# A change to a kernel

A Trainium2 kernel in raw Bass. Each change is traced through the code before it is run; then its result is given, and at the end why.

## The inputs

From the reference program:

~~~python
D_MODEL = 1024
BATCH = 1
SEQ = 512
DEPTH = 2
MEM_LEN = 256
N_MIXERS = 3
HEAD_DIM = 64
N_MIX_HEADS = 12
MIX_WIDTH = N_MIX_HEADS * HEAD_DIM
N_MEM_HEADS = 4
MEM_WIDTH = N_MEM_HEADS * HEAD_DIM
OUT_WIDTH = MIX_WIDTH + MEM_WIDTH
Q_BLOCK = 128
MLA_Q_RANK = 256
MLA_KV_RANK = 128
MLA_NOPE_DIM = 64
MLA_ROPE_DIM = 32
MLA_QK_DIM = MLA_NOPE_DIM + MLA_ROPE_DIM
MLA_V_DIM = 64
ROPE_THETA = 10000.0
MOBA_BLOCK = 256
MOBA_TOPK = 3
D_FF = 2816
CONV_WIDTH = 3
EPS = 1e-6
POS_OFFSET_MAX = 1024
FOX_IN = 3 * MIX_WIDTH + N_MIX_HEADS + MEM_WIDTH
MLA_IN = MLA_Q_RANK + MLA_KV_RANK + MLA_ROPE_DIM + MEM_WIDTH
MOBA_IN = 3 * MIX_WIDTH + MEM_WIDTH
DEPTH_2 = 1
ATTN_WIDTH = D_MODEL // 2
N_Q_HEADS = ATTN_WIDTH // HEAD_DIM
N_KV_HEADS = N_Q_HEADS // 4
Q_PER_KV = N_Q_HEADS // N_KV_HEADS
WINDOW = 128
BLOCK = 128
CONV_CH = D_MODEL // 4
CONV_WIDTH_2 = 31
MEM_WIDTH_2 = D_MODEL // 4
N_MEM_HEADS_2 = MEM_WIDTH_2 // HEAD_DIM
MIX_WIDTH_2 = ATTN_WIDTH + CONV_CH + MEM_WIDTH_2
def setup_inputs(seed=0):
    out = dict(first_inputs(seed))
    for name, value in second_inputs(seed + 1).items():
        if name != "x":
            out[name + "_2"] = value
    return out
def setup_inputs(seed=0):
    import zlib
    import numpy as np
    out = dict(_drawn_inputs(seed))
    spreads = {}
    factors = {'mem_norm': 8.0,
     'mem_q_gain': 8.0,
     'mem_k_gain': 8.0,
     'fox_q_gain': 4.802,
     'fox_k_gain': 4.248,
     'mla_qa_norm': 8.0,
     'mla_kva_norm': 5.012,
     'mla_q_gain': 8.0,
     'mla_k_gain': 8.0,
     'ffn_conv_b': 5.217,
     'g_ffn1_2': 3.58,
     'g_mix_2': 3.976,
     'g_q_2': 8.0,
     'g_k_2': 8.0,
     'sinks_2': 200.0,
     'b_dw_2': 33.816,
     'g_conv_ln_2': 30.685,
     'b_conv_ln_2': 64.0,
     'g_mem_2': 8.0,
     'g_mq_2': 8.0,
     'g_mk_2': 8.0,
     'g_ffn2_2': 3.858}
    for name, (base, spread) in spreads.items():
        noise = np.random.default_rng([zlib.crc32(name.encode()), seed]).standard_normal(out[name].shape)
        drawn = base * np.exp(spread * noise) if base else spread * noise
        out[name] = jnp.asarray(drawn.astype(out[name].dtype))
    for name, factor in factors.items():
        out[name] = (out[name] * factor).astype(out[name].dtype)
    return out
~~~

## The kernel

This version passes the check below. Parts that the changes do not touch are left out, as marked.

~~~python
from contextlib import ExitStack
import numpy as np
from concourse import mybir
F32 = mybir.dt.float32
F32R = mybir.dt.float32r
BF16 = mybir.dt.bfloat16
I32 = mybir.dt.int32
ALU = mybir.AluOpType
ACT = mybir.ActivationFunctionType
AX = mybir.AxisListType.X
T = 512
MEM = 256
D = 1024
KC = D // 128
# ... lines 15 to 29 left out
BLK_ORDER = (0, 1, 2, 3, 4, 5, 6, 7)
# ... lines 31 to 38 left out
def out_parts(first, late):
    return ([(c, first, late) for c in range(OPEN)] + [(c, late, 8) for c in range(OPEN)]
            + [(c, first, 8) for c in range(OPEN, 8)])
def up_cols(what, g):
    return (384 * g, 384 * g + 128, 384 * g + 256, None) if what == "mla_q" else tuple(range(512 * g, 512 * g + 512, 128))
def weight_plan():
    t = []
    def out(name, layer, col, rows=8, row0=0):
# ... lines 47 to 56 left out
    def wide(name, layer, cols, rows=8):
# ... lines 58 to 60 left out
    def opened(name, layer, order, parts):
        for c, n0, n1 in parts:
            for k in order[n0:n1]:
                t.append((name, layer, 128 * k, 128 * c))
    def rows(n0, n1):
        return [(c, n0, n1) for c in range(8)]
# ... lines 67 to 87 left out
    for what, c in BLK_GROUPS:
        if what == "row":
# ... lines 90 to 96 stand in the diff
          ("f2", 8), ("mq0", 1), ("mq1", 1), ("foxq", 1), ("gq2", 1), ("gmq2", 1), ("mlaq", 1),
          ("mk0", 1), ("mk1", 1), ("foxk", 1), ("gk2", 1), ("gmk2", 1), ("mlak", 1), ("qa", 2), ("kva", 1),
          ("bf", 12), ("db", 2), ("lg", 2), ("lb", 2), ("sink", 8), ("fr", 24), ("gr", 32),
          ("dw", 62), ("cw0", 132), ("cb0", 44), ("cw1", 132), ("cb1", 44)]
def param_plan():
    at, n = {}, 0
    for name, k in PARAMS:
        at[name] = n
# ... lines 105 to 107 left out
    def __init__(self, nc, ctx, clock):
        self.nc, self.ctx, self.sems, self.count, self.value = nc, ctx, {}, {}, {}
        self.clock, self.when = clock, {}
    def mark(self, name, key, sem=None):
        sem = sem or name
        if sem not in self.sems:
# ... lines 114 to 120 left out
    def sem(self, name):
        return self.sems[name]
class Once:
    def __init__(self, eng):
        self.eng, self.seen = eng, {}
    def wait_ge(self, sem, value):
        if self.seen.get(sem, 0) < value:
            self.seen[sem] = value
            self.eng.wait_ge(sem, value)
class Local:
    def __init__(self, sem):
        self.sem, self.n = sem, 0
    def up(self):
        self.n += 1
        return 1
class Slots:
    def __init__(self, n, need):
        self.n, self.at, self.of, self.before, self.need = n, -1, {}, {}, need
        self.freed = [[] for _ in range(n)]
    def take(self, key, freed, slot=None):
        if slot is None:
            self.at = (self.at + 1) % self.n
            slot = self.at
        self.need(self.freed[slot])
        self.of[key], self.before[key] = slot, self.freed[slot]
        self.freed[slot] = freed
        return slot
class Step:
    def __init__(self, kind, key, a):
        self.kind, self.key, self.a = kind, key, a
RAISES = {
# ... lines 152 to 158 stand in the diff
    "evac": ("evac.act",),
# ... lines 160 to 170 left out
    "pmax": ("pmax.dve",),
    "pexp": ("pexp.act",),
# ... lines 173 to 178 stand in the diff
    "pbcast": ("pbcast.pe",),
# ... lines 180 to 207 left out
def program(nc, io):
    with ExitStack() as ctx:
        def sb(name, shape, dt=F32):
            return ctx.enter_context(nc.sbuf_tensor(name, shape, dt))
        def sem(name):
            return ctx.enter_context(nc.semaphore(name))
# ... lines 214 to 218 left out
        SEL = CB[0:76, 384:396]
        EPSC = sb("EPSC", [128, 2])
        NSINK = sb("NSINK", [128, 8])
# ... lines 222 to 231 left out
        IDENT, ONES2 = CONST[:, 0:128], CONST[:, 128:130]
# ... lines 233 to 237 left out
        QR = sb("QR", [128, 5, 16])
# ... lines 239 to 263 left out
        PP = [mb(f"PP{i}", [128, T]) for i in range(4)]
        PT = [mb(f"PT{i}", [128, T]) for i in range(2)]
        tops = []
        YB = [mb(f"YB{i}", [128, 4, 256], F32, own) for i in range(2)]
        QP = [tuple(mb(f"{n}{i}", [128, T], F32R, own) for n in ("FQH", "FQL", "FKH", "FKL")) for i in range(2)]
        VP = [mb(f"VP{i}", [128, 4, 256], F32, own) for i in range(2)]
# ... lines 270 to 272 left out
        YQ = [mb(f"YQ{i}", [128, 16, 96], F32, own) for i in range(2)]
        YK = mb("YK", [128, 16, 96], F32, own)
# ... lines 275 to 280 left out
        BQ, BK = wide_pair("BQ", [128, 4, T]), wide_pair("BK", [128, T])
# ... lines 282 to 293 left out
        PAR = sb("PAR", [128, NPAR])
# ... lines 295 to 301 stand in the diff
        lo, hi = slice(0, 64), slice(64, 128)
        def par(name, i=0, rows=slice(0, 128), n=1):
# ... lines 304 to 306 left out
        done = Signals(nc, ctx, now)
        s_par, s_parb, s_const, s_cb, s_tri = (sem(n) for n in ("s_par", "s_parb", "s_const", "s_cb", "s_tri"))
        s_x = [sem(f"s_x{c}") for c in range(KC)]
# ... lines 310 to 312 left out
        v_in, a_in, g_in = Local(sem("s_dve_in")), Local(sem("s_act_in")), Local(sem("s_pool_in"))
# ... lines 314 to 317 left out
        pend, polls, side, credit, pace, inside, order = [], [], [], [0.0], [0.0], [False], [0]
        def after(n, f):
            order[0] += 1
            pend.append((now[0] + n, order[0], f))
        def when(tokens, f, lag=0):
# ... lines 323 to 353 left out
        def idle():
            if not side or not side_step():
                now[0] += 1
                settle()
            assert now[0] < 1e5
# ... lines 359 to 361 left out
        def ready(tokens, lag=3):
            return all(t in done.value and done.when.get(t, 0) <= now[0] - lag for t in tokens)
        def until(tokens, lag=3):
            while not ready(tokens, lag) and (side or pend or polls):
                idle()
        def need(tokens):
            for t in tokens:
                while t not in done.value:
                    due = [x for x in polls if all(y in done.value for y in x[0])]
                    if due:
                        polls.remove(due[0])
                        due[0][2]()
                    elif pend:
                        first_pending()
                    elif side and not inside[0]:
                        side_step()
                    else:
# ... lines 379 to 385 stand in the diff
            for name in RAISES[kind]:
                done.mark(name, key)
# ... lines 388 to 390 left out
        def pick(n, among):
# ... lines 392 to 397 stand in the diff
            wanted[0] = max(wanted[0], n)
            while splits_at[0] <= min(wanted[0], n_units - 1):
# ... lines 400 to 408 left out
            def __init__(self, name, layer, col, rhs, freed, N=T, row0=0, ks=None):
                self.name, self.layer, self.col, self.rhs, self.N, self.row0 = name, layer, col, rhs, N, row0
                self.ks, self.at = ks or range(len(rhs)), 0
                self.g = dense_at[0]
                dense_at[0] += 1
                self.bank = psum.take(("dense", self.g), freed(self.g), pick(1, ring)[0])
                held.add(self.bank)
# ... lines 416 to 443 left out
            def __init__(self, name, layer, cols, parts, outs, banks, freed):
                self.name, self.layer, self.cols, self.parts, self.outs = name, layer, cols, parts, outs
                self.g = dense_at[0]
                dense_at[0] += 1
                self.banks = [("wide", self.g, b) for b in banks]
                for key in self.banks:
                    psum.take(key, freed(self.g), key[2])
# ... lines 451 to 486 left out
        def dense(name, layer, col, rhs, freed, N=T, row0=0):
# ... lines 488 to 493 left out
        class Norm:
            def __init__(self, name, X, gain, N=T, acc=None, free=None, parts=None):
                self.name, self.X, self.gain, self.N, self.free = name, X, gain, N, free
                self.acc = ACC[:, :] if acc is None else acc
                self.parts = parts or (lambda c: (HNh[:, c, :], HNl[:, c, :]))
                self.out, self.got, self.summed = [], [], False
            def part(self, c, free, lag=0):
# ... lines 501 to 505 left out
                if lag:
                    after(lag, low)
                else:
# ... lines 509 to 518 stand in the diff
                    self.part(c, self.free)
                self.square(c)
            def finish(self, free):
                if not self.out:
                    for c in range(KC):
                        self.part(c, free)
# ... lines 525 to 538 left out
        class Pair:
# ... lines 540 to 548 stand in the diff
        def mem_pairs(m, c0, got, R, g):
# ... lines 550 to 557 stand in the diff
                self.id = n_att[0]
                n_att[0] += 1
            def out(self, chunk):
                return (AOH[:, chunk, :], AOL[:, chunk, :], [("pmix.dve", (self.id, chunk))])
            def last(self, n, signal):
                return (signal, (self.id, n, 3))
            def back(self, n, i, d):
                f = 4 * n + i - d
                return (self.id, f // 4, f % 4) if f >= 0 else None
            def score(self, n, i):
# ... lines 568 to 607 stand in the diff
                if i == 3:
                    need([("precip.dve", jkey)])
                    aux = aux_bank(("pbcast", jkey), [("pspread.act", ckey)])
                    step("pbcast", jkey, S=PSTAT[pstats.of[jkey]], bank=aux)
                    def spread():
                        x = tmp.take(("pmix", ckey), [("pmix.dve", ckey)])
# ... lines 614 to 626 stand in the diff
                free = self.free(job.chunk)
                need(free)
# ... lines 629 to 631 left out
            def run(self):
                scored = turned = None
                flat = [(n, i) for n in range(len(self.jobs)) for i in range(4)]
                for tile in flat + [None, None]:
# ... lines 636 to 644 left out
                    scored, turned = tile, scored
# ... lines 646 to 651 left out
        def row_chunks(name, layer, order, n0, n1, rhs):
# ... lines 653 to 658 stand in the diff
        def projection(name, layer, order, first, late, rhs, norm, att):
            opened = {}
            def fed(d, c):
# ... lines 662 to 668 stand in the diff
                        until([att.last(len(att.jobs) - 1, "pscore.pe")], 0)
                        ring[:] = [0, 1, 2, 3, 4, 5]
                    opened[c] = Group(name, layer, 128 * c, rhs, lambda g, c=c: [("project.dve", (name, layer, c, first))],
                                      ks=order[first:])
                for k in order[n0:n1]:
                    until(rhs[k][2])
                    opened[c].put(1)
# ... lines 676 to 688 stand in the diff
                    cols = ((gate, 128 * c), (up, off + 128 * c))
                    freed = [[("conv.dve", (key, x))] for x in range(2)] if conv else [[("silu.act", key)], [("gated.mul", key)]]
                    opened = [dense(n, layer, col, last.out, f) for (n, col), f in zip(cols, freed)] if first else []
# ... lines 692 to 723 left out
        def wide(norm, name, cols, outs, banks, copies, use, freed=lambda g: [], take=lambda g: (None, []), halves=1, lag=3):
# ... lines 725 to 742 left out
        def up(name, p, parts, copies, take, each):
            g, n0, cols = dense_at[0], tiles_at[0], up_cols(name, p)
            dense_at[0] += 1
            tiles_at[0] += UT * len(parts)
            width, units = 128 * sum(c is not None for c in cols), [n0 // UT + k for k in range(len(parts))]
            for k in range(len(parts)):
                for x, c in enumerate(cols):
                    assert plan[n0 + UT * k + x] == (None if c is None else (name, 0, 128 * k, c))
            split_to(units[-1] + AHEAD)
            for part in parts:
                need(part[2])
            dst, before = take(g)
            def evac(t, bank):
                need(before)
                step("evac", (g, t), copies=copies(dst, t, PS[bank][:, 0:width]), before=before,
                     got=[("dense", (g, t)), ("rnorm.dve", (g_lat, 0))])
                each(g, dst, t)
            for t in range(4):
                bank = pick(1, aux_ring)[0]
                psum.take(("up", g, t), [("evac.act", (g, t))], bank)
                step("up", (g, t), n=n0, parts=parts, t=t, out=PS[bank][:, 0:width])
                done.mark("dense", (g, t), "dense")
                if t == 3:
                    for u in units:
                        done.value["unit", u] = done("dense", (g, t))
                        done.when["unit", u] = now[0]
                    split_to(units[-1] + 1 + AHEAD)
                after(0.3, lambda t=t, bank=bank: evac(t, bank))
                beat(len(parts) * width / T)
            return g
        def take_y(bufs, last):
            def take(g):
                i = ys.take(g, [("qturn.pe", (g, last))])
                return bufs[i], ys.before[g]
            return take
        class Form:
            def __init__(self, squares, roots, scales, rots=()):
                self.squares, self.roots, self.scales, self.rots = squares, roots, scales, rots
# ... lines 781 to 802 left out
        def roots(g, F, h, S, out=None, lag=1.5):
# ... lines 804 to 808 left out
        def unscaled(g, F, got, dsts, h, keep, lag=1.0):
# ... lines 810 to 824 left out
        def heads(g, F, got, dsts, h0=0, h1=None, lags=(2, 2, 3.5, 4, 2.5), S=None):
# ... lines 826 to 843 left out
            def root():
                for h in list(range(len(F.roots)))[part]:
                    roots(g, F, h, S)
                after(lags[2], scale)
# ... lines 848 to 857 left out
        def turn(g, x, got, dst, lag=1):
# ... lines 859 to 889 left out
        norm = Norm("mix0", XT, "mix0", free=[])
# ... lines 891 to 923 left out
        jobs = mem_pairs(0, 0, mq_got, QR[:, 0, :], g_mq0)
# ... lines 925 to 929 left out
        att = Pairs(jobs, fox_free)
# ... lines 931 to 952 left out
        norm = Norm("nf0", XT, "nf0", free=[("dense", g)])
# ... lines 954 to 961 left out
        last, norm = norm, Norm("mix1", XT, "mix1")
# ... lines 963 to 988 left out
        mq_got, (banks, outs) = [("qsplit.dve", (g_mq, c)) for c in range(2)], halved([4, 5])
# ... lines 990 to 999 left out
        jobs = mem_pairs(0, 0, mq_got, QR[:, 1, :], g_mq)
# ... lines 1001 to 1004 left out
        att = Pairs(jobs, mla_free)
# ... lines 1006 to 1058 left out
                def root():
                    roots(g, F, 0, S)
                    after(3, scale)
# ... lines 1062 to 1095 left out
        norm = Norm("nf1", XT, "nf1", free=[att.last(6, "pscore.pe"), ("dense", (gk, 3)), ("dense", g_mq)])
        projection("w_out", 1, OUT_ORDER, 5, 7, rhs, norm, att)
        last, norm = norm, Norm("f1", XT, "f1")
        ffn(1, "ffn_w_up", "ffn_w_up", "ffn_w_down", 1, FF, last, True, 1.0, norm)
        step("tables", 1)
        last, norm = norm, Norm("mix2", XT, "mix2")
# ... lines 1102 to 1151 left out
        def kv_use(g, Y, h):
            if h:
                y = Y.rearrange("p t c -> p (t c)")[:, 0:512].rearrange("p (a d) -> p a d", d=64)
                M = [RT[:, 128 * x:128 * x + 128].rearrange("p (a b) -> p a b", b=16) for x in range(2)]
# ... lines 1156 to 1166 left out
        tiles = [(0, 128, [(0, MCAUS)])] + [(128 * (i - 1), 256, [(0, MPREV), (128, MCAUS)]) for i in range(1, 4)]
        pair_got, mq_got = [[] for _ in range(4)], [[], []]
        jobs = [Pair([(BQ[0][r, n, :], BQ[1][r, n, :]) for r in (lo, hi)], [(BK[0][r, :], BK[1][r, :]) for r in (lo, hi)],
                     VB[:, :, :], tiles, n, pair_got[n], sink=(n, 4 + n), wants=3) for n in range(4)]
# ... lines 1171 to 1180 stand in the diff
        for what, c in BLK_GROUPS:
# ... lines 1182 to 1184 left out
            banks, two = halved([0, 1])
# ... lines 1186 to 1208 left out
            rhs[4 + n] = (AOH[:, 4 + n, :], AOL[:, 4 + n, :], [("lnlow.dve", n)])
# ... lines 1210 to 1216 stand in the diff
            w = Once(pe)
            for s in steps:
# ... lines 1219 to 1223 left out
                    out, n_k = PS[a["bank"]][:, 0:a["N"]], len(a["tiles"])
                    for c, (n, xh, xl, got) in enumerate(a["tiles"]):
# ... lines 1226 to 1274 left out
                    pe.matmul(PS[a["bank"]][:, 0:nm.N], ONES, nm.acc, start=True, stop=True).then_inc(done.sem("total.pe"), 1)
# ... lines 1276 to 1301 left out
                    p.then_inc(done.sem("cum.pe"), 1)
# ... lines 1303 to 1309 stand in the diff
                    if i == 0:
# ... lines 1311 to 1315 left out
                    qs, ks = slice(128 * i, 128 * i + 128), slice(k0, k0 + nk)
# ... lines 1317 to 1328 stand in the diff
                            p = pe.matmul(out[x][:, col:col + 128], IDB, mask, start=False, stop=(m == len(masks) - 1))
# ... lines 1330 to 1341 stand in the diff
                    k0, nk, _ = job.tiles[i]
# ... lines 1343 to 1356 stand in the diff
                        w.wait_ge(*done(*t))
# ... lines 1358 to 1377 left out
        def vector(dve):
            w = Once(dve)
            def stt(*x):
                ins = dve.scalar_tensor_tensor(*x)
                return ins
            for s in steps:
# ... lines 1384 to 1391 left out
                elif k == "plow":
# ... lines 1393 to 1398 left out
                    stt(a["l"], nm.X[:, c, 0:nm.N], par(nm.gain, c), a["h"], ALU.mult,
                        ALU.subtract).then_inc(done.sem("part.dve"), 1)
# ... lines 1401 to 1407 stand in the diff
                        w.wait_ge(*done("feed.dve", (nm.name, c - 1)))
                        dve.tensor_tensor(nm.acc, nm.acc, S[:, 0:nm.N], ALU.add).then_inc(done.sem("feed.dve"), 1)
                elif k == "scale":
# ... lines 1411 to 1413 left out
                    dve.tensor_tensor(ps, ps, nm.acc, ALU.mult).then_inc(done.sem("scale.dve"), 1)
                elif k == "ssum":
# ... lines 1416 to 1418 left out
                    dve.tensor_reduce(a["out"], a["Q"], AX, ALU.add).then_inc(done.sem("ssum.dve"), 1)
# ... lines 1420 to 1444 left out
                    dve.tensor_tensor(a["dst"], a["src"], a["R"], ALU.mult).then_inc(done.sem("tnorm.dve"), 1)
# ... lines 1446 to 1465 left out
                elif k == "cum":
                    r = slice(0, 12)
                    A, B = a["A"][r, :], PS[a["bank"]][r, :]
# ... lines 1469 to 1475 left out
                    stt(A, B, -1.0, c1, ALU.mult, ALU.subtract).then_inc(v_in.sem, v_in.up())
# ... lines 1477 to 1479 left out
                    dve.tensor_copy(CUMB[32:44, :], c2).then_inc(v_in.sem, v_in.up())
                    dve.tensor_tensor(A, A, c2, ALU.subtract).then_inc(v_in.sem, v_in.up())
# ... lines 1482 to 1512 stand in the diff
                        w.wait_ge(*done("pexp.act", a["last"] + (x,)))
                    if a["job"].sink is not None:
                        w.wait_ge(*done("psink.act", key))
                        dve.tensor_tensor(St[:, :, 1, :], St[:, :, 1, :], St[:, :, 2, :],
                                          ALU.add).then_inc(v_in.sem, v_in.up())
                        w.wait_ge(v_in.sem, v_in.n)
                    dve.reciprocal(St[:, :, 3, :], St[:, :, 1, :]).then_inc(done.sem("precip.dve"), 1)
                elif k == "pmul":
                    F = a["F"][:, :]
                    w.wait_ge(*done("pvals.pe", a["last"]))
# ... lines 1523 to 1532 left out
                    dve.tensor_tensor(x, PS[a["bank"]][:, :], x, ALU.add).then_inc(done.sem("project.dve"), 1)
# ... lines 1534 to 1560 left out
                    stt(x, PS[a["bank"]][:, :], a["weight"], x, ALU.mult, ALU.add).then_inc(done.sem("down.dve"), 1)
# ... lines 1562 to 1601 left out
                    dve.tensor_tensor(HX[key][:, 30:30 + T], PS[a["bank"]][:, :], SG[key],
                                      ALU.mult).then_inc(done.sem("glu_b.dve"), 1)
# ... lines 1604 to 1643 left out
        def scalar(act):
# ... lines 1645 to 1647 left out
            for s in steps:
                k, key, a = s.kind, s.key, s.a
                if k == "split":
# ... lines 1651 to 1655 left out
                    act.activation(h[:, :], r[:, :], ACT.Copy).then_inc(done.sem("split.act"), 1)
                elif k == "part":
                    nm, c = a["norm"], a["c"]
                    w.wait_ge(s_par, 16)
                    for t in a["free"]:
                        w.wait_ge(*done(*t))
# ... lines 1662 to 1674 stand in the diff
                    act.activation(nm.acc, PS[a["bank"]][:, 0:nm.N], ACT.Ln, bias=EPSC[:, 0:1],
                                   scale=1.0 / D).then_inc(a_in.sem, a_in.up())
                    w.wait_ge(a_in.sem, a_in.n)
                    act.activation(nm.acc, nm.acc, ACT.Exp, scale=-0.5).then_inc(done.sem("total.act"), 1)
                elif k == "totalc":
                    n = a["norm"].N // 128
                    w.wait_ge(*done("totalc.pe", key))
                    act.activation(a["out"], PS[a["bank"]][:, 0:2 * n].rearrange("p (t x) -> p t x", x=2)[:, :, 0], ACT.Ln,
                                   bias=EPSC[:, 0:1], scale=1.0 / D).then_inc(a_in.sem, a_in.up())
                    w.wait_ge(a_in.sem, a_in.n)
                    act.activation(a["out"], a["out"], ACT.Exp, scale=-0.5).then_inc(done.sem("totalc.act"), 1)
# ... lines 1686 to 1704 left out
                elif k == "qhigh":
# ... lines 1706 to 1709 left out
                    act.activation(a["h"], a["src"], ACT.Copy,
                                   scale=1.0 if a["gain"] is None else a["gain"]).then_inc(done.sem("qsplit.act"), 1)
                elif k == "gate":
# ... lines 1713 to 1716 left out
                    act.activation(L, L, ACT.Exp, scale=-1.0).then_inc(a_in.sem, a_in.up())
# ... lines 1718 to 1735 stand in the diff
                    w.wait_ge(*done("pmix.mul", key))
# ... lines 1737 to 1744 stand in the diff
                    for t in a["before"]:
                        w.wait_ge(*done(*t))
                    w.wait_ge(*done("pbcast.pe", a["jkey"]))
                    act.activation(a["F"][:, :], PS[a["bank"]][:, :], ACT.Copy).then_inc(done.sem("pspread.act"), 1)
                elif k == "conv":
# ... lines 1750 to 1752 left out
                    w.wait_ge(*done("scale.dve", a["g"]))
                    act.activation(CV[cv.of[key]][:, :], PS[a["bank"]][:, :], ACT.Identity,
                                   bias=par(f"cb{a['layer']}", a["idx"]),
                                   scale=par(f"cw{a['layer']}", 3 * a["idx"] + 2)).then_inc(done.sem("conv.act"), 1)
# ... lines 1757 to 1762 left out
                elif k == "gated":
                    G = GF[gf.of[key]]
                    if a["conv"]:
                        A = CV[cv.of[key, 0]]
# ... lines 1767 to 1778 left out
                    act.activation(SG[key], PS[a["bank"]][:, :], ACT.Sigmoid).then_inc(done.sem("glu_a.act"), 1)
# ... lines 1780 to 1817 left out
            pool.tensor_scalar(NSINK[:, :], par("sink", 0, n=8), -1.0, None, ALU.mult).then_inc(s_gain, 1)
# ... lines 1819 to 1878 left out
        def sync(sp):
# ... lines 1880 to 1896 left out
            for s in steps:
# ... lines 1898 to 1902 left out
                    sp.dma_start(RAW[u % NRAW][:, :], io["w"][u]).then_inc(s_raw[u % NRAW], 16)
# ... lines 1904 to 1910 stand in the diff
                    sp.dma_start(io["out"][:, key, :], XT[:, key, :]).then_inc(s_out, 16)
            sp.wait_ge(s_out, 16 * KC)
# ... lines 1913 to 1927 left out
    src = {
        "w_mem_kv": f["w_mem_kv"], "w_mem_kv_2": f["w_mem_kv_2"][0],
        "fox": np.concatenate([fox[:, 2304:2316], pad, fox[:, :2304], fox[:, 2316:]], 1),
        "mla": np.concatenate([mla[:, 416:], kr, kr, kr, kr, mla[:, :384]], 1),
        "mla_q": f["mla_w_q_up"][0], "mla_kv": f["mla_w_kv_up"][0],
        "w_out_2": np.concatenate([o2[0:512].reshape(2, 4, 64, D).transpose(1, 0, 2, 3).reshape(512, D), o2[512:]]),
# ... lines 1934 to 1944 left out
    for i, key in enumerate(plan):
# ... lines 1946 to 1950 left out
    def rows(a):
        return np.concatenate([a, np.zeros(128 - a.size, a.dtype)]).reshape(128, 1)
# ... lines 1953 to 1975 left out
    parts = [p[name] for name, _ in PARAMS]
# ... lines 1977 to 2001 left out
    got = r.results[0]["out_x"]
    return np.ascontiguousarray(got.transpose(1, 0, 2).reshape(D, T).T)[None]
~~~

## The check

Each version is built for the chip and then run in the instruction-level simulator with its race detector on. The run must end, and the outputs must be finite and agree with the reference within bounds. A version can fail by a data race, a semaphore race, a deadlock, NaN or inf, wrong values, a read of memory that it has not written, or a refusal by the build. The simulator fills memory that was never written with NaN and refuses most reads of bytes that still belong to an earlier tile. The race detector takes semaphore waits and drains, with what follows from them, as order. Queue order serves between TensorE's matmuls and transposes, except in the row-tile case below; on another engine it does not order a compute instruction's write after an earlier compute instruction's read, whatever the distance. It also counts as data races, when nothing orders them, two engines on one PSUM bank and 32-partition quadrant, reads included; two matmuls from different row tiles of one tiling mode into one bank and quadrant; and two Pool instructions in which different Q7 cores both read or both write the same 16 partitions, the cores being counted from each operand's start partition. A wait on an engine's compute instruction covers its earlier compute instructions. Most reads of SBUF or PSUM bytes last written under another tensor's name are refused, padding included.

## Change 1, to the kernel above

~~~diff
--- before.py
+++ after.py
@@ -90,7 +90,7 @@
             out("w_in_2", 0, 128 * c)
         else:
             wide("w_in_2", 0, (c, c + 128))
-    opened("w_out_2", 0, BLK_ORDER, rows(0, 2) + out_parts(2, 7))
+    opened("w_out_2", 0, BLK_ORDER, rows(0, 2) + rows(2, 4) + out_parts(4, 7))
     ffn("w_ffn2_gate_2", "w_ffn2_up_2", "w_ffn2_down_2", 0, 0)
     return t
 PARAMS = [("mix0", 8), ("mix1", 8), ("nf0", 8), ("nf1", 8), ("memn", 8), ("f1", 8), ("mix2", 8), ("memn2", 8),
@@ -152,7 +152,8 @@
     "split": ("split.act", "split.dve"),
     "part": ("part.act",),
     "plow": ("part.dve",),
-    "feed": ("feed.act", "feed.dve"),
+    "square": ("square.act",),
+    "feed": ("feed.dve",),
     "total": ("total.pe", "total.act"),
     "totalc": ("totalc.pe", "totalc.act"),
     "scale": ("scale.dve",),
@@ -173,6 +174,7 @@
     "pturn": ("pturn.pe",),
     "pcopya": ("pcopy.dve",),
     "pcopyb": ("pcopy.act",),
+    "pcopy": ("pcopy.act",),
     "pvals": ("pvals.pe",),
     "psink": ("psink.act",),
     "precip": ("precip.dve",),
@@ -295,7 +297,8 @@
         CUMB = sb("CUMB", [128, T], BF16)
         PSTAT = [sb(f"PSTAT{i}", [128, 2, 4, 4]) for i in range(2)]
         GATE = [sb(f"GATE{i}", [128, 4, 12]) for i in range(2)]
-        PS = [ctx.enter_context(nc.psum_tensor(f"PS{i}", [128, T], F32)) for i in range(8)]
+        PSA = ctx.enter_context(nc.psum_tensor("PSA", [128, 8, T], F32))
+        PS = [PSA[:, i, :] for i in range(8)]
         ACCM = [RS[0][:, 0:MEM], RS[0][:, MEM:2 * MEM]]
         TRI = RS[1][:, 0:128]
         CA = [x[:, :] for x in RS]
@@ -379,7 +382,7 @@
                         break
         steps = []
         psum = Slots(8, need)
-        sq, tmp, cv, gf, ys, ss, pstats = (Slots(n, need) for n in (2, 3, 4, 2, 2, 2, 2))
+        sq, tmp, cv, gf, ys, ss, pstats, pp, pt = (Slots(n, need) for n in (2, 3, 4, 2, 2, 2, 2, 4, 2))
         ring, aux_ring, att_ring, held = [0, 1], [7], [2, 3, 4, 5, 7], set()
         def step(kind, key, **a):
             steps.append(Step(kind, key, a))
@@ -392,6 +395,10 @@
             def age(b):
                 return max((done.when.get(t, 0) if t in done.value else 1e9 for t in psum.freed[b]), default=-1)
             return sorted(set(among) - held, key=lambda b: (age(b), b))[:n]
+        def pick_pair(among):
+            order = pick(8, among)
+            pairs = [(b, b + 1) for b in order if b + 1 in order]
+            return min(pairs, key=lambda x: max(order.index(b) for b in x)) if pairs else order[0:2]
         def aux_bank(key, freed):
             return psum.take(key, freed, pick(1, aux_ring)[0])
         def split_to(n):
@@ -509,10 +516,16 @@
                     low()
             def fed(self, c):
                 return ("feed.dve", (self.name, c))
-            def square(self, c):
+            def square(self, c, lag=0):
                 key = ("feed", self.name, c)
                 sq.take(key, [self.fed(c)])
-                step("feed", (self.name, c), norm=self, c=c, got=self.got[c], sq=key)
+                step("square", (self.name, c), norm=self, c=c, got=self.got[c], sq=key)
+                def add():
+                    step("feed", (self.name, c), norm=self, c=c, sq=key)
+                if lag:
+                    after(lag, add)
+                else:
+                    add()
             def feed(self, c, got):
                 self.got.append(got)
                 if self.free is not None:
@@ -540,9 +553,9 @@
             def __init__(self, q, k, v, tiles, chunk, got, cum=None, sink=None, lag=3, wants=0):
                 self.q, self.k, self.v, self.tiles, self.chunk, self.got = q, k, v, tiles, chunk, got
                 self.cum, self.sink, self.lag, self.wants = cum, sink, lag, wants
-                self.roots = None
+                self.roots, self.both = None, False
             def scaled_by(self, R, col, got):
-                self.roots = (lambda i, x: R[:, col(i, x):col(i, x) + 1], got)
+                self.roots = (lambda i: R[:, col(i):col(i) + 2], got)
                 return self
             def ready(self):
                 return len(self.got) >= self.wants and ready(self.got, self.lag)
@@ -550,8 +563,19 @@
             return [Pair([(AOH[r, c0 + c, :], AOL[r, c0 + c, :]) for r in (lo, hi)],
                          [(KMH[r, m, c, :], KML[r, m, c, :]) for r in (lo, hi)],
                          VMEM[:, m, :, 128 * c:128 * c + 128], [(0, MEM, [])] * 4, 6 + c, got[c:c + 1] + kv_got[m]).scaled_by(
-                             R, lambda i, x, c=c: 4 * i + 2 * c + x, [("rnorm.dve", (g, h)) for h in range(2)])
+                             R, lambda i, c=c: 4 * i + 2 * c, [("rnorm.dve", (g, h)) for h in range(2)])
                     for c in range(2)]
+        class Tile:
+            def __init__(self, job, i, key, banks):
+                self.nk, self.key, self.banks, self.P, self.PT = job.tiles[i][1], key, banks, [], []
+                self.narrow = self.nk <= 256
+                self.parts = 1 if self.narrow else 2
+                self.joint = self.narrow and banks[1] == banks[0] + 1
+            def of(self, bufs, at, x):
+                return bufs[at[0]][:, 256 * x:256 * x + self.nk] if self.narrow else bufs[at[x]][:, 0:self.nk]
+            def scores(self, xs):
+                a, b = self.banks
+                return PSA[:, a:b + 1, 0:self.nk] if xs == slice(0, 2) else PS[self.banks[xs.start]][:, 0:self.nk]
         class Pairs:
             def __init__(self, jobs, free):
                 self.jobs, self.free, self.at = jobs, free, {}
@@ -568,40 +592,54 @@
                 job, key, jkey = self.jobs[n], (self.id, n, i), (self.id, n)
                 if i == 0:
                     pstats.take(jkey, [("pbcast.pe", jkey)])
-                self.at[key] = banks = pick(2, att_ring)
-                held.update(banks)
-                for x in range(2):
-                    psum.take(("pscore", key, x), [("pexp.act", key + (x,))], banks[x])
-                step("pscore", key, job=job, i=i, banks=banks)
-                S, tokens, turned = PSTAT[pstats.of[jkey]], pstats.before[jkey], self.back(n, i, 2)
+                self.at[key] = t = Tile(job, i, key, pick_pair(att_ring) if job.tiles[i][1] <= 256 else pick(2, att_ring))
+                held.update(t.banks)
+                for x, b in enumerate(t.banks):
+                    psum.take(("pscore", key, x), [("pexp.act", key + (x,))], b)
+                step("pscore", key, job=job, i=i, t=t)
+                S, tokens = PSTAT[pstats.of[jkey]], pstats.before[jkey]
                 def rest():
                     need(job.roots[1] if job.roots else [])
+                    for xs in ((slice(0, 2),) if t.joint else (slice(0, 1), slice(1, 2))):
+                        step("pmax", key + (xs.start,), job=job, i=i, xs=xs, S=S, tile=key, before=tokens, src=t.scores(xs))
+                    free = []
+                    for n_ in range(t.parts):
+                        t.P.append(pp.take(("pp", key, n_), [("pturn.pe", key + (x,)) for x in range(2) if t.narrow or x == n_]))
+                        free += pp.before["pp", key, n_]
                     for x in range(2):
-                        step("pmax", key + (x,), job=job, i=i, x=x, S=S, tile=key, before=tokens, bank=banks[x])
-                    for x in range(2):
-                        step("pexp", key + (x,), job=job, i=i, x=x, S=S, P=PP[2 * (i % 2) + x], before=tokens,
-                             bank=banks[x], turned=[("pturn.pe", turned + (x,))] if turned else [])
+                        step("pexp", key + (x,), job=job, i=i, x=x, S=S, P=t.of(PP, t.P, x), before=tokens, src=t.scores(slice(x, x + 1)),
+                             turned=free, top=("pmax.dve", key + (0 if t.joint else x,)))
                 after(0.4, rest)
                 return 0.4 + 1.4 * job.tiles[i][1] / 512
             def turn(self, n, i):
                 job, key = self.jobs[n], (self.id, n, i)
                 need([("pexp.act", key + (1,))])
-                banks = self.at[key]
+                t = self.at[key]
+                t.copied = [("pcopy.act", key + (1,))] + ([] if job.both and t.narrow else [("pcopy.dve", key + (0,))])
+                for n_, b in enumerate(t.banks[0:t.parts]):
+                    psum.take(("pturn", key, n_), t.copied if t.narrow else [x for x in t.copied if x[1][-1] == n_], b)
                 for x in range(2):
-                    psum.take(("pturn", key, x), [(("pcopy.dve", "pcopy.act")[x], key + (x,))], banks[x])
-                    step("pturn", key + (x,), job=job, i=i, P=PP[2 * (i % 2) + x], bank=banks[x], x=x)
-                held.difference_update(banks)
-                prev = self.back(n, i, 1)
-                free = [("pvals.pe", prev)] if prev else []
+                    step("pturn", key + (x,), job=job, i=i, P=t.of(PP, t.P, x), out=t.of(PS, t.banks, x), x=x,
+                         before=psum.before["pturn", key, x] if x < t.parts else [])
+                held.difference_update(t.banks)
                 def copies():
                     if i == 3:
                         self.recip(n)
-                    for x in range(2):
-                        step(("pcopya", "pcopyb")[x], key + (x,), job=job, i=i, bank=banks[x], PT=PT[x], free=free)
+                    free = []
+                    for n_ in range(t.parts):
+                        t.PT.append(pt.take(("pt", key, n_), [("pvals.pe", key)]))
+                        free += pt.before["pt", key, n_]
+                    if job.both and t.narrow:
+                        both = lambda bufs, at: bufs[at[0]][:, :].rearrange("p (x k) -> p x k", x=2)[:, :, 0:t.nk]
+                        step("pcopy", key + (1,), src=both(PS, t.banks), dst=both(PT, t.PT), free=free)
+                    else:
+                        for x in range(2):
+                            step(("pcopya", "pcopyb")[x], key + (x,), src=t.of(PS, t.banks, x), dst=t.of(PT, t.PT, x), free=free)
                 after(0.6, copies)
                 return 0.25 * job.tiles[i][1] / 128
             def values(self, n, i):
                 job, key, jkey, ckey = self.jobs[n], (self.id, n, i), (self.id, n), (self.id, self.jobs[n].chunk)
+                t = self.at[key]
                 need([("pcopy.act", key + (1,))])
                 if i == 0:
                     psum.take(("pvals", jkey), [("pmix.mul", ckey)], 6)
@@ -614,13 +652,13 @@
                         step("pspread", ckey, jkey=jkey, bank=aux, F=TMP[x], before=tmp.before["pmix", ckey])
                         after(0.4, lambda: self.mix(n))
                     after(0.3, spread)
-                step("pvals", key, job=job, i=i, jkey=jkey)
+                step("pvals", key, job=job, i=i, jkey=jkey, t=t)
                 return 0.3 * job.tiles[i][1] / 128 + (0.8 if i == 3 else 0)
             def recip(self, n):
                 job, jkey = self.jobs[n], (self.id, n)
                 S = PSTAT[pstats.of[jkey]]
                 if job.sink is not None:
-                    step("psink", jkey, job=job, S=S, last=(self.id, n, 3))
+                    step("psink", jkey, job=job, S=S, last=(self.id, n, 3, 0 if self.at[self.id, n, 3].joint else 1))
                 step("precip", jkey, job=job, S=S, last=(self.id, n, 3))
             def mix(self, n):
                 job, key = self.jobs[n], (self.id, self.jobs[n].chunk)
@@ -653,6 +691,8 @@
             for c in range(KC):
                 for k in order[n0:n1]:
                     until(rhs[k][2], 1)
+                while held >= set(ring):
+                    idle()
                 d = Group(name, layer, 128 * c, rhs, lambda g: [("project.dve", (name, layer, c, n0))], ks=order[n0:n1])
                 d.put(n1 - n0)
                 after(0.5, lambda c=c, d=d: added(name, layer, c, n0, d))
@@ -662,7 +702,6 @@
                 added(name, layer, c, first, d)
                 norm.got.append(("project.dve", (name, layer, c, first)))
                 norm.part(c, norm.free, 1.3)
-                after(8, lambda: norm.square(c))
             for c, n0, n1 in out_parts(first, late):
                 if n0 == first:
                     if c == 2:
@@ -676,13 +715,15 @@
                 if n1 == KC:
                     after(0.5, lambda d=opened[c], c=c: fed(d, c))
             until([("part.dve", (norm.name, KC - 1))], 0)
+            for c in range(KC):
+                after(0.5 + 1.3 * c, lambda c=c: norm.square(c, 1.2))
         def ffn(f, gate, up, down, layer, off, last, conv, weight, norm, between=None):
             ring[:], aux_ring[:] = [0, 1, 2, 3, 4], [5, 6]
             pace[0] = 0.0
             for s in range(2):
                 parts = []
                 for q in range(HALF):
-                    if between and (s, q) == (0, 2):
+                    if between and (s, q) == (0, 8):
                         between()
                     c, key = HALF * s + q, (f, s, q)
                     first = (s, q) == (0, 0)
@@ -1171,10 +1212,12 @@
         roots_of = {what: dense_at[0] + n for n, what in enumerate(BLK_GROUPS)}
         for n, j in enumerate(jobs):
             g = roots_of["q", 512 + 256 * (n // 2)]
-            j.scaled_by(QR[:, 3 + n // 2, :], lambda i, x, n=n: 4 * i + 2 * (n % 2) + x, [("rnorm.dve", (g, h)) for h in range(2)])
+            j.scaled_by(QR[:, 3 + n // 2, :], lambda i, n=n: 4 * i + 2 * (n % 2), [("rnorm.dve", (g, h)) for h in range(2)])
         jobs += mem_pairs(1, 6, [], QR[:, 2, :], roots_of["mq", 1280])
         for c, j in enumerate(jobs[4:]):
             j.got, j.wants = mq_got[c], 4
+        for j in jobs:
+            j.both = True
         att = Pairs(jobs, lambda c: [])
         atts.append(att)
         side.append(att.run())
@@ -1210,7 +1253,8 @@
         norm = Norm("f2", XT, "f2", free=[("dense", g)])
         pace[0] = 1.5
         row_chunks("w_out_2", 0, BLK_ORDER, 0, 2, rhs)
-        projection("w_out_2", 0, BLK_ORDER, 2, 7, rhs, norm, att)
+        row_chunks("w_out_2", 0, BLK_ORDER, 2, 4, rhs)
+        projection("w_out_2", 0, BLK_ORDER, 4, 7, rhs, norm, att)
         ffn(3, "w_ffn2_gate_2", "w_ffn2_up_2", "w_ffn2_down_2", 0, 0, norm, False, 0.5, None)
         assert tiles_at[0] == len(plan)
         def tensor(pe):
@@ -1303,7 +1347,8 @@
                 elif k == "pscore":
                     job, i = a["job"], a["i"]
                     k0, nk, masks = job.tiles[i]
-                    out = [PS[b] for b in a["banks"]]
+                    tile = a["t"]
+                    out = [tile.scores(slice(x, x + 1)) for x in range(2)]
                     for x in range(2):
                         for t in psum.before["pscore", key, x]:
                             w.wait_ge(*done(*t))
@@ -1317,12 +1362,12 @@
                     ends = not masks and job.cum is None
                     for n, (qx, kx) in enumerate(((0, 0), (0, 1), (1, 0))):
                         for x in range(2):
-                            p = pe.matmul(out[x][:, 0:nk], job.q[x][qx][:, qs], job.k[x][kx][:, ks], start=(n == 0),
+                            p = pe.matmul(out[x], job.q[x][qx][:, qs], job.k[x][kx][:, ks], start=(n == 0),
                                           stop=(ends and n == 2))
                     for x in range(2):
                         if job.cum is not None:
                             h = job.cum[x]
-                            p = pe.matmul(out[x][:, 0:nk], SEL[:, h:h + 1].broadcast_to([76, 128]), CUMB[0:76, ks],
+                            p = pe.matmul(out[x], SEL[:, h:h + 1].broadcast_to([76, 128]), CUMB[0:76, ks],
                                           start=False, stop=not masks)
                     for m, (col, mask) in enumerate(masks):
                         for x in range(2):
@@ -1330,12 +1375,12 @@
                     p.then_inc(done.sem("pscore.pe"), 1)
                 elif k == "pturn":
                     nb = a["job"].tiles[a["i"]][1] // 128
-                    for t in psum.before["pturn", key[:3], a["x"]]:
+                    for t in a["before"]:
                         w.wait_ge(*done(*t))
                     w.wait_ge(*done("pexp.act", key))
                     for x in range(nb):
                         c = slice(128 * x, 128 * x + 128)
-                        p = pe.transpose(PS[a["bank"]][:, c], a["P"][:, c], IDENT)
+                        p = pe.transpose(a["out"][:, c], a["P"][:, c], IDENT)
                     p.then_inc(done.sem("pturn.pe"), 1)
                 elif k == "pvals":
                     job, i = a["job"], a["i"]
@@ -1343,14 +1388,15 @@
                     if i == 0:
                         for t in psum.before["pvals", a["jkey"]]:
                             w.wait_ge(*done(*t))
-                    w.wait_ge(*done("pcopy.dve", key + (0,)))
-                    w.wait_ge(*done("pcopy.act", key + (1,)))
+                    tile = a["t"]
+                    for t in tile.copied:
+                        w.wait_ge(*done(*t))
                     nb = nk // 128
                     for j in range(nb):
                         for x in range(2):
                             r = slice(64 * x, 64 * x + 64)
                             p = pe.matmul(PS[6][r, 128 * i:128 * i + 128], job.v[:, k0 // 128 + j, r],
-                                          PT[x][:, 128 * j:128 * j + 128], start=(j == 0), stop=(j == nb - 1))
+                                          tile.of(PT, tile.PT, x)[:, 128 * j:128 * j + 128], start=(j == 0), stop=(j == nb - 1))
                     p.then_inc(done.sem("pvals.pe"), 1)
                 elif k == "pbcast":
                     for t in psum.before["pbcast", key]:
@@ -1401,7 +1447,7 @@
                 elif k == "feed":
                     nm, c = a["norm"], a["c"]
                     S = SQ[sq.of[a["sq"]]]
-                    w.wait_ge(*done("feed.act", key))
+                    w.wait_ge(*done("square.act", key))
                     if c == 0:
                         dve.tensor_copy(nm.acc, S[:, 0:nm.N]).then_inc(done.sem("feed.dve"), 1)
                     else:
@@ -1482,31 +1528,30 @@
                     w.wait_ge(v_in.sem, v_in.n)
                     dve.tensor_copy(CUMB[64:76, :], A).then_inc(done.sem("cum.dve"), 1)
                 elif k == "pmax":
-                    St, i, x, nk = a["S"], a["i"], a["x"], a["job"].tiles[a["i"]][1]
                     for t in a["before"]:
                         w.wait_ge(*done(*t))
                     w.wait_ge(*done("pscore.pe", a["tile"]))
-                    top = St[:, x, 0, i:i + 1]
-                    m = dve.tensor_reduce(top, PS[a["bank"]][:, 0:nk], AX, ALU.max, negate=True)
+                    top = a["S"][:, a["xs"], 0, a["i"]]
+                    m = dve.tensor_reduce(top, a["src"], AX, ALU.max, negate=True)
                     if a["job"].roots:
                         root, got = a["job"].roots
                         m.then_inc(v_in.sem, v_in.up())
                         w.wait_ge(v_in.sem, v_in.n)
                         for t in got:
                             w.wait_ge(*done(*t))
+                        m = dve.tensor_tensor(top, top, root(a["i"])[:, a["xs"]], ALU.mult)
                         if a["job"].sink is not None:
-                            h = a["job"].sink[x]
+                            m.then_inc(v_in.sem, v_in.up())
+                            w.wait_ge(v_in.sem, v_in.n)
                             w.wait_ge(s_gain, 6)
-                            m = stt(top, top, root(i, x), NSINK[:, h:h + 1], ALU.mult, ALU.min)
-                        else:
-                            m = dve.tensor_tensor(top, top, root(i, x), ALU.mult)
+                            h = a["job"].sink[0]
+                            m = dve.tensor_tensor(top, top, NSINK[:, h:h + 5:4][:, a["xs"]], ALU.min)
                     m.then_inc(done.sem("pmax.dve"), 1)
                 elif k == "pcopya":
-                    nk = a["job"].tiles[a["i"]][1]
                     for t in a["free"]:
                         w.wait_ge(*done(*t))
                     w.wait_ge(*done("pturn.pe", key))
-                    dve.tensor_copy(a["PT"][:, 0:nk], PS[a["bank"]][:, 0:nk]).then_inc(done.sem("pcopy.dve"), 1)
+                    dve.tensor_copy(a["dst"], a["src"]).then_inc(done.sem("pcopy.dve"), 1)
                 elif k == "precip":
                     St = a["S"]
                     for x in range(2):
@@ -1662,13 +1707,13 @@
                     w.wait_ge(*done(*a["got"]))
                     act.activation(a["h"], nm.X[:, c, 0:nm.N], ACT.Copy,
                                    scale=par(nm.gain, c)).then_inc(done.sem("part.act"), 1)
-                elif k == "feed":
+                elif k == "square":
                     nm, c = a["norm"], a["c"]
                     for t in sq.before[a["sq"]]:
                         w.wait_ge(*done(*t))
                     w.wait_ge(*done(*a["got"]))
                     act.activation(SQ[sq.of[a["sq"]]][:, 0:nm.N], nm.X[:, c, 0:nm.N],
-                                   ACT.Square).then_inc(done.sem("feed.act"), 1)
+                                   ACT.Square).then_inc(done.sem("square.act"), 1)
                 elif k == "total":
                     nm = a["norm"]
                     w.wait_ge(*done("total.pe", key))
@@ -1718,18 +1763,18 @@
                     w.wait_ge(a_in.sem, a_in.n)
                     act.activation(L, L, ACT.Ln, bias=EPSC[:, 1:2]).then_inc(done.sem("gate.act"), 1)
                 elif k == "pexp":
-                    St, i, x, nk = a["S"], a["i"], a["x"], a["job"].tiles[a["i"]][1]
+                    St, i, x, roots = a["S"], a["i"], a["x"], a["job"].roots
                     for t in a["before"] + a["turned"]:
                         w.wait_ge(*done(*t))
-                    w.wait_ge(*done("pmax.dve", key))
-                    act.activation(a["P"][:, 0:nk], PS[a["bank"]][:, 0:nk], ACT.Exp, bias=St[:, x, 0, i:i + 1],
-                                   scale=a["job"].roots[0](i, x) if a["job"].roots else 1.0, accum_out=St[:, x, 1, i:i + 1]).then_inc(done.sem("pexp.act"), 1)
-                elif k == "pcopyb":
-                    nk = a["job"].tiles[a["i"]][1]
+                    w.wait_ge(*done(*a["top"]))
+                    act.activation(a["P"], a["src"], ACT.Exp, bias=St[:, x, 0, i:i + 1],
+                                   scale=roots[0](i)[:, x:x + 1] if roots else 1.0,
+                                   accum_out=St[:, x, 1, i:i + 1]).then_inc(done.sem("pexp.act"), 1)
+                elif k in ("pcopyb", "pcopy"):
                     for t in a["free"]:
                         w.wait_ge(*done(*t))
                     w.wait_ge(*done("pturn.pe", key))
-                    act.activation(a["PT"][:, 0:nk], PS[a["bank"]][:, 0:nk], ACT.Copy).then_inc(done.sem("pcopy.act"), 1)
+                    act.activation(a["dst"], a["src"], ACT.Copy).then_inc(done.sem("pcopy.act"), 1)
                 elif k == "pmul":
                     for t in a["free"]:
                         w.wait_ge(*done(*t))
@@ -1737,8 +1782,8 @@
                     act.activation(a["h"], a["F"][:, :], ACT.Copy).then_inc(done.sem("pmix.act"), 1)
                 elif k == "psink":
                     St = a["S"]
+                    w.wait_ge(*done("pmax.dve", a["last"]))
                     for x in range(2):
-                        w.wait_ge(*done("pmax.dve", a["last"] + (x,)))
                         z = act.activation(St[:, x, 2, :], St[:, x, 0, :], ACT.Exp, bias=par("sink", a["job"].sink[x]))
                     z.then_inc(done.sem("psink.act"), 1)
                 elif k == "pspread":
@@ -1904,7 +1949,7 @@
                 elif k == "memload":
                     w.wait_ge(*done("part.act", ("mem0", KC - 1)))
                     w.wait_ge(*done("part.dve", ("mem0", KC - 1)))
-                    w.wait_ge(*done("feed.act", ("mem0", KC - 1)))
+                    w.wait_ge(*done("square.act", ("mem0", KC - 1)))
                     sp.dma_start(MT[:, :, :], io["mem"][1]).then_inc(s_mem[1], 16)
                 elif k == "store":
                     w.wait_ge(*done(*a["got"]))
~~~

### Trace

1. Hunks in order.
- Plan: `w_out_2` becomes `rows(0, 2) + rows(2, 4) + out_parts(4, 7)`.
- RAISES: `square.act` split from `feed`; new `pcopy` raising `pcopy.act`.
- PSUM: eight tensors `PS{i}` become `PSA` [128, 8, 512] F32, `PS` being views.
- New slot pools `pp` (4) and `pt` (2); new `pick_pair`.
- `square(c, lag)` emits a `square` step on ACT and a later `feed` step on DVE.
- `Pair.both = False`; roots become two-column slices.
- New `Tile`: a tile with nk <= 256 is narrow and puts both heads in halves of one buffer.
- `score`, `turn`, `values`, `recip`: joint pmax, slot-taken P and PT, turn into one bank if narrow, copies from it.
- `row_chunks` idles while the ring is held; `projection` schedules squares at its end; `between` moves to q = 8.
- Third part: `j.both = True` for its jobs; an extra `row_chunks(..., 2, 4, ...)`.
- Engine code follows: pscore, pturn, pvals, feed, pmax, pcopya, square, pexp, pcopyb/pcopy, psink, memload.

2. Plan against issue order. The plan lists (c, 0..2), then (c, 2..4) for eight c, then `out_parts(4, 7)`. The code calls `row_chunks(..., 0, 2)`, `row_chunks(..., 2, 4)`, `projection(..., 4, 7)`. Tiles of row 2 and row 3 are consumed once. The token `("project.dve", (name, layer, c, n0))` has n0 = 0, 2, 4, all distinct. The orders agree.

3. `PSA` space. 8 x 512 x 4 = 16384 bytes per partition, which is all of PSUM, as the eight banks were. Each `PS[i]` is still one 2 KiB bank. Matmul outputs `tile.scores(slice(x, x + 1))` give `PS[banks[x]][:, 0:nk]`, inside one bank. Nothing is lost here.

4. Joint pmax. `PSA[:, a:b + 1, 0:nk]` is [128, 2, nk], reduced along X to `S[:, 0:2, 0, i]`, [128, 2]. The Trainium skill's advanced-details page says one instruction may read several PSUM banks. The root operand `R[:, col:col + 2]` has col = 4i + 2c, at most 4*3 + 2 + 2 = 16 columns of QR's 16. The sink slice `NSINK[:, h:h + 5:4]` for h = 3 takes columns 3 and 7, which fits `sink=(n, 4 + n)`. Between the reduce, the multiply and the min, each earlier one increments `v_in.sem` and is waited for. Sound.

5. Does pexp wait for the right pmax? `top=("pmax.dve", key + (0 if t.joint else x,))`, and pmax is issued as `key + (xs.start,)`, which is 0 when joint, otherwise 0 and 1. psink's `last` ends in 0 when joint, otherwise 1; the wait on pmax 1 also covers pmax 0. All tokens exist.

6. P slots. For narrow tiles f = 0, 1, 2, 3, 4, `pp` gives slots 0, 1, 2, 3, 0; tile 4's pexp has `turned=free`, holding both pturn tokens of tile 0. A wide tile takes two slots, 0,1 or 2,3, and each part carries its own x. Both pexp steps wait on the whole list. The reuse of PP is ordered.

7. PT slots. `pt` has 2 slots, each freed by `pvals.pe` of its tile. `free` gathers the freed tokens of each slot taken, and all copies wait on them. If `need` finds a pvals step not yet issued, the wait remains in `free`, and pvals sits on PE behind other copies only, not behind this one. No cycle shows in the printed lines.

8. Turn bank for a narrow tile. `of(PS, t.banks, x)` is `bufs[at[0]][:, 256 * x:256 * x + self.nk]`, so with nk = 256 x = 0 writes columns 0:256 of bank banks[0] and x = 1 columns 256:512 of the same bank. With `t.parts` = 1 one take is made, whose `before` holds `pexp.act key + (0,)`; the x = 0 pturn waits for it, and x = 1 waits for `pexp.act key + (1,)`. The write after the score's read is ordered.

9. Who reads that bank next? With `job.both` one ACT `pcopy` with key + (1,) waits for `pturn.pe key + (1,)`, and since a wait covers earlier PE instructions, both turns are complete. One reader, no other engine. That path holds.

10. The other path: narrow but `both` False. Is there such a job? `Pair.__init__` sets `self.both = False`; the only line that sets True is `for j in jobs: j.both = True` in the third part. `jobs = mem_pairs(0, 0, mq_got, QR[:, 0, :], g_mq0)` in the first and `QR[:, 1, :]` in the second build Pairs with tiles `[(0, MEM, [])] * 4`, MEM = 256, so nk = 256 <= 256: narrow. `both` is a new name, so omitted unchanged lines cannot set it. These jobs are narrow with `both` False.

11. Those copies run as `step(("pcopya", "pcopyb")[x], key + (x,), src=t.of(PS, t.banks, x), ...)`. Take tile (id, 0, 0), say with banks (2, 3).
- `pcopya` on DVE: waits `free`, then `pturn.pe key + (0,)`, and reads bank 2, columns 0:256, all 128 partitions.
- `pcopyb` on ACT: waits `free`, then `pturn.pe key + (1,)`, and reads bank 2, columns 256:512, all partitions.

Is either ordered against the other? pcopya has no wait on any ACT token beyond what pturn 0 implies, which is pexp, earlier. pcopyb has no wait on `pcopy.dve`. `free` names only older pvals. Nothing orders them: two engines access one bank and quadrant.

12. Also PE's pturn x = 1 writes bank 2, columns 256:512. Its waits are `before` = [] and `pexp.act key + (1,)`; nothing waits for `pcopy.dve key + (0,)`. pcopya starts after pturn 0 alone, so DVE's read of bank 2 is unordered against PE's write there. The Trainium skill's PSUM page says disjoint columns of one bank and quadrant still collide, reads against reads included.

13. In the earlier form, x = 0 and x = 1 had separate `banks[x]`, and the same waits sufficed. The new shared bank removed that separation on this path only.

14. Remaining places. pvals waits for `tile.copied`, which holds both copy tokens on this path, and for `both` only the ACT one. The square/feed split: feed waits `square.act key`, and square c + 2 waits for feed c through `sq.before`. memload waits `square.act ("mem0", 7)`, which the new step raises. The `while held >= set(ring)` loop ends once a turn releases banks, though lines on idle's side work are partly left out. For `between` at q = 8, HALF stands in lines left out.

15. Weighing. Nothing printed suggests a build refusal or a deadlock before simulation. The unordered pair in steps 11 and 12 occurs in the first memory-attention job of the first layer, on every schedule, since no semaphore connects the two copies. The forecast is a data race reported as a PSUM bank conflict between VectorE and ScalarE, or TensorE, on a narrow tile's turn bank.

Verdict before the run: it fails with a data race (chance of passing: 4 in 100).

### Result

The version failed with a data race.

~~~text
PsumBankConflict: PSUM bank conflict (core 0): DVE READ(PSA) and the earlier PE WRITE(PSA) both use PSUM bank 4, partitions 0-31, and nothing orders them: the earlier instruction is PE instruction #338 and engine DVE is only synchronized with PE instructions through #336.
Prior Instruction I-446 :  PE Matmult out=[dt.float32@PSA_set+2432:[[4096, 128], [1, 128]]] in=[dt.float32@CONST_set:[[130, 128], [1, 128]], dt.float32@PP0_set+384:[[512, 128], [1, 128]]] start_tensor_calc=True stop_tensor_calc=True is_transpose=True tile_size=(128, 128) tile_position=(0, 0)  update:S[s_pturn_pe]++1
Current Instruction I-12807 : DVE TensorCopy wait:S[s_pturn_pe]>=1 out=[dt.float32@PT0_set:[[512, 128], [1, 256]]] in=[dt.float32@PSA_set+2048:[[4096, 128], [1, 256]]]  update:S[s_pcopy_dve]++1
~~~

## Trying a fix

Step 12 found it. Matmult I-446, PE #338, is the x = 1 `pturn` writing bank 4, columns 384:512; `TensorCopy` I-12807 is `pcopya`, reading from 2048 after PE #336, the x = 0 turn. Jobs without `both` need one turn bank per head, which also parts step 11's copies.

~~~diff
--- before.py
+++ after.py
@@ -616,10 +616,12 @@
                 need([("pexp.act", key + (1,))])
                 t = self.at[key]
-                t.copied = [("pcopy.act", key + (1,))] + ([] if job.both and t.narrow else [("pcopy.dve", key + (0,))])
-                for n_, b in enumerate(t.banks[0:t.parts]):
-                    psum.take(("pturn", key, n_), t.copied if t.narrow else [x for x in t.copied if x[1][-1] == n_], b)
+                one = job.both and t.narrow
+                t.copied = [("pcopy.act", key + (1,))] + ([] if one else [("pcopy.dve", key + (0,))])
+                flat = [t.of(PS, t.banks, x) if one else t.scores(slice(x, x + 1)) for x in range(2)]
+                for n_, b in enumerate(t.banks[0:1 if one else 2]):
+                    psum.take(("pturn", key, n_), t.copied if one else [x for x in t.copied if x[1][-1] == n_], b)
                 for x in range(2):
-                    step("pturn", key + (x,), job=job, i=i, P=t.of(PP, t.P, x), out=t.of(PS, t.banks, x), x=x,
-                         before=psum.before["pturn", key, x] if x < t.parts else [])
+                    step("pturn", key + (x,), job=job, i=i, P=t.of(PP, t.P, x), out=flat[x], x=x,
+                         before=psum.before.get(("pturn", key, x), []))
                 held.difference_update(t.banks)
                 def copies():
@@ -635,5 +637,5 @@
                     else:
                         for x in range(2):
-                            step(("pcopya", "pcopyb")[x], key + (x,), src=t.of(PS, t.banks, x), dst=t.of(PT, t.PT, x), free=free)
+                            step(("pcopya", "pcopyb")[x], key + (x,), src=flat[x], dst=t.of(PT, t.PT, x), free=free)
                 after(0.6, copies)
                 return 0.25 * job.tiles[i][1] / 128
~~~

Narrow tiles without `both` now turn head x into `banks[x]`, columns 0:nk, so VectorE and ScalarE read different banks and each copy waits for its own turn. Both banks are already held and are freed by their own copy token. No memory is added; the halves of PP and PT stay disjoint, and `both` tiles keep one bank and one copy. The main risk is a later fault in the rotated slots or the square and feed split, hidden by this early stop. Chance of passing: 76 in 100.

The patched version deadlocked.

~~~text
DeadlockException: Deadlock detected!
simulate(): machine quiescent with 24 timeline(s) still parked — deadlock:
  core 0 I-13533: parked on SemWait { wait: SyncWait { sync_type: semaphore, id: 128, ant_name: Some("s_split_act"), wait_mode: sem_ge_imm, wait_value: Some(83), wait_reg: None }, receive_overhead_ns: 11 }
  core 0 I-19247: parked on SemWait { wait: SyncWait { sync_type: semaphore, id: 133, ant_name: Some("s_feed_dve"), wait_mode: sem_ge_imm, wait_value: Some(27), wait_reg: None }, receive_overhead_ns: 8 }
  core 0 I-19249: parked on DeviceAcquire { device: Engine { engine: Activation, component: WAIT_STAGE }, role: OTHER, parts: DeviceParts { mask: 65535, mode: 0 } }
  core 0 I-19251: parked on DeviceAcquire { device: Engine { engine: Activation, component: WAIT_STAGE }, role: OTHER, parts: DeviceParts { mask: 65535, mode: 0 } }
[cut]
~~~

### A second try, on top of the first

The first fault is gone; a deadlock that it hid shows. An ACT instruction waits for `s_feed_dve` 27, and I-13533, likely the DVE split, for `s_split_act` 83; the rest is cut. After likely three norms (24 feeds), 27 is the third of `nf0`. `projection` pends eight squares while each feed comes 1.2 later. If the clock jumps, `sq.take` for square 2 calls `need` for feed 0, which runs pended squares first. One takes the same slot inside that call; `take` then reads `self.freed[slot]` anew, so the outer square waits for a feed emitted later, behind a DVE split that needs the blocked ACT queue. The squares must follow the feeds: each feed now pends the next square 0.1 later, keeping the 1.3 spacing and the lag, so no `sq` slot is taken before its feed exists.

~~~diff
--- before.py
+++ after.py
@@ -523,4 +523,6 @@
                 def add():
                     step("feed", (self.name, c), norm=self, c=c, sq=key)
+                    if lag and c + 1 < KC:
+                        after(0.1, lambda: self.square(c + 1, lag))
                 if lag:
                     after(lag, add)
@@ -718,6 +720,5 @@
                     after(0.5, lambda d=opened[c], c=c: fed(d, c))
             until([("part.dve", (norm.name, KC - 1))], 0)
-            for c in range(KC):
-                after(0.5 + 1.3 * c, lambda c=c: norm.square(c, 1.2))
+            after(0.5, lambda: norm.square(0, 1.2))
         def ffn(f, gate, up, down, layer, off, last, conv, weight, norm, between=None):
             ring[:], aux_ring[:] = [0, 1, 2, 3, 4], [5, 6]
~~~

Square c + 1 is emitted only after feed c, so `need` inside `sq.take` finds its token at once, nothing nests there, and every square waits for an earlier step. The feeds stay in order 0 to 7. A later `need` for feed 7 still reaches it, because each callback pends the next one. No memory or semaphore is added. What remains is a left-out reader that counts on all squares being pended together, or another fault further on in the second or third part. Chance of passing: 72 in 100.

The patched version passed the check.

The patched version passes, so both faults are cured; it was not run on a chip. The first patch alone ended in the deadlock; the second was not run without the first. Given up is the single turn bank for narrow tiles without `both`; no semaphore wait is added. `Slots.take` still rereads `self.freed[slot]` after `need`. That the clock jumps and pended squares nest is a guess at left-out lines. In "no `sq` slot is taken before its feed exists", the feed meant is the slot's previous one.

## Why change 1 failed

The rule is the check's and the PSUM page's: two engines on one bank and 32-partition quadrant need an order between them, disjoint columns and two reads included. In the passing kernel each head had its own `banks[x]`, so the same waits on `pturn.pe` sufficed. The page measures a TensorE write against a VectorE read as an error with wrong data, so a chip would be harmed whenever the two overlap (not run).

A second fault lay behind it. Each engine takes the steps in one common order, so a wait for a step emitted later can close a cycle through another queue. `Slots.take` calls `need` on the old freed list but stores `self.freed[slot]` read afterwards; a take nested in that call leaves the outer key a token that was never checked. Before the change, `square` made one step that raised both feed tokens, so the token of the slot's earlier user was already marked. The lag of 1.2 removed that. How the takes nest rests on left-out lines.

The trace in hindsight. The forecast was right. Steps 8, 10 and 12 decided it: shared bank, jobs with `both` False, head 1's turn unordered against `pcopya`. Step 11's VectorE and ScalarE pair is not reported, though it follows from the same lines, and the patched version removes both.

Step 12 is false in "nothing waits for `pcopy.dve key + (0,)`": `pvals` waits for it through `tile.copied`, as step 14 says, and the bank's next user through the freed list. Head 1's turn and `pcopyb` do not.

Step 13's "on this path only" is false: by step 8 every narrow tile shares one bank, and jobs with `both` True are spared by their single copy. Step 15's "first memory-attention job" rests partly on left-out job lines, and step 14's held-ring loop on left-out idle lines.

The deadlock shown by the first try was missed. Step 14's "square c + 2 waits for feed c through `sq.before`" holds only if no other take of that slot runs inside `need`, and step 15's sentence that nothing printed suggests a deadlock overlooks the lagged feed and the second read of `self.freed[slot]`.

To carry over. When a change packs two producers' outputs into one PSUM bank, check on every path, also those the new flag leaves out, that any two accesses from different engines to one bank and 32-partition quadrant are ordered one way or the other, two reads and disjoint columns included. When it delays the step that frees a slot, check that no later take of that slot can run inside the wait for it.
